# A change to a kernel

A Trainium2 kernel in raw Bass. Each change is traced through the code before it is run; then its result is given, and at the end why.

## The inputs

From the reference program:

~~~python
D_MODEL = 1024
BATCH = 1
SEQ = 256
DEPTH = 1
HEAD_DIM = 64
RWKV_HEADS = 12
RWKV_WIDTH = RWKV_HEADS * HEAD_DIM
DECAY_LORA = 64
ICLR_LORA = 64
GATE_LORA = 128
ATTN_GROUPS = ((128, 1), (512, 4), (2048, 16))
HEADS_PER_GROUP = 4
ATTN_HEADS = HEADS_PER_GROUP * len(ATTN_GROUPS)
ATTN_WIDTH = ATTN_HEADS * HEAD_DIM
ATTN_OUT_WIDTH = HEADS_PER_GROUP * HEAD_DIM
ATTN_BLOCK = 128
ROPE_THETA = 10000.0
D_FF = -(-8 * D_MODEL // (3 * 256)) * 256
SHIFT_WIDTH = 3 * RWKV_WIDTH + DECAY_LORA + ICLR_LORA + GATE_LORA
IN_WIDTH = SHIFT_WIDTH + 3 * ATTN_WIDTH + 2 * D_MODEL
NORM_EPS = 1e-6
GN_EPS = 64e-5
DEPTH_2 = 2
HEAD_DIM_2 = D_MODEL // 16
NSA_HEADS = 8
NSA_KV_GROUPS = 2
FOX_HEADS = 4
MOBA_HEADS = 4
MIX_WIDTH = (NSA_HEADS + FOX_HEADS + MOBA_HEADS) * HEAD_DIM_2
ROPE_DIM = HEAD_DIM_2 // 4
ROPE_THETA_2 = 500000.0
CMP_LEN = 32
CMP_STRIDE = 16
CMP_HIDDEN = 4 * HEAD_DIM_2
SLC_LEN = 64
SLC_TOPN = 8
WIN = 512
MOBA_BLOCK = 256
MOBA_TOPK = 3
QBLOCK = 128
def setup_inputs(seed=0):
    out = dict(first_inputs(seed))
    for name, value in second_inputs(seed + 1).items():
        if name != "x":
            out[name + "_2"] = value
    return out
def setup_inputs(seed=0):
    import zlib
    import numpy as np
    out = dict(_drawn_inputs(seed))
    spreads = {}
    factors = {'g_post_mix': 3.297,
     'w2': 8.0,
     'k_k': 3.583,
     'k_a': 2.856,
     'lnx_w': 4.956,
     'lnx_b': 8.0,
     'g_pre_ffn': 2.757,
     'g_post_ffn': 4.017,
     'norm_g_2': 3.259,
     'b_ada_2': 5.547,
     'fox_fbias_2': 64.0,
     'cmp_pos_2': 6.478}
    for name, (base, spread) in spreads.items():
        noise = np.random.default_rng([zlib.crc32(name.encode()), seed]).standard_normal(out[name].shape)
        drawn = base * np.exp(spread * noise) if base else spread * noise
        out[name] = __import__('jax').numpy.asarray(drawn.astype(out[name].dtype))
    for name, factor in factors.items():
        out[name] = (out[name] * factor).astype(out[name].dtype)
    return out
~~~

## The kernel

This version passes the check below. Parts that the changes do not touch are left out, as marked.

~~~python
import math
from contextlib import ExitStack
import numpy as np
import concourse.bass as bass
from concourse import mybir
F32 = mybir.dt.float32
F32R = mybir.dt.float32r
I32 = mybir.dt.int32
ACT = mybir.ActivationFunctionType
ALU = mybir.AluOpType
AX = mybir.AxisListType
P = 128
D = 1024
S = 256
NT = S // P
KD = D // P
# ... lines 17 to 19 left out
HD = 64
SCALE = HD ** -0.5
RW = 768
PAIRS = RW // P
# ... lines 24 to 53 left out
LAYER_AT, LAYER_N = columns(LAYER_WIDTHS)
IN2_WIDTHS = (512, 512, 512, 512, 512, 284)
IN2_AT = tuple(8 * sum(IN2_WIDTHS[:i]) for i in range(len(IN2_WIDTHS)))
def constants():
# ... lines 58 to 65 left out
    row, col = i[:, None], i[None, :]
# ... lines 67 to 117 left out
def rows_chunked(w):
    k, n = w.shape
    return np.ascontiguousarray(w.T.reshape(n // 512, 4, P, k).transpose(0, 2, 1, 3).reshape(n // 512, P, 4 * k))
def layout(inp):
# ... lines 122 to 130 left out
    layers = np.stack([np.concatenate([
        cols(g["b_ada_2"][l]), cols(g["norm_g_2"][l].reshape(-1)), np.broadcast_to(g["fox_fbias_2"][l][None], (P, 4)),
# ... lines 133 to 159 left out
    return {
        "const": const, "params": params, "layers": layers,
        "early": np.concatenate([np.concatenate([g["w2"][0], g["a2"][0]], 0), g["g2"][0], early], 1),
        "x": g["x"][0].reshape(NT, P, D).transpose(1, 0, 2).reshape(P, NT * D),
        "pos": g["positions_2"], "c": g["c"], "c_2": g["c_2"],
# ... lines 165 to 177 left out
G_GATES = G_MIX1 + 10
G_FFN1 = G_GATES + 8
# ... lines 180 to 183 left out
class Steps:
    def __init__(self, engine, sem):
        self.engine, self.sem, self.base, self.n = engine, sem, 0, 0
# ... lines 187 to 189 left out
    def settle(self):
        self.engine.wait_ge(self.sem, self.base + self.n)
# ... lines 192 to 195 left out
def build(nc, T, out):
    with ExitStack() as ctx:
# ... lines 198 to 205 left out
        hT = sb("hT", [P, KD, S])
        ring = sb("ring", [P, 2, SLOT])
        ring_down = sb("ring_down", [P, 2, 2 * D])
        scratch = sb("scratch", [P, 3072])
        act_t = scratch[:, 0:1024].rearrange("p (b k n) -> p b k n", b=2, k=2)
        silu = scratch[:, 1024:2048].rearrange("p (b n) -> p b n", b=2)
        fin = scratch[:, 2048:3072].rearrange("p (t n) -> p t n", t=2)
        row = sb("row", [P, D])
# ... lines 214 to 217 left out
        mod_gate = sb("mod_gate", [P, 3, KD])
        stat = sb("stat", [P, 48])
        cos2 = sb("cos2", [P, S])
        sin2 = sb("sin2", [P, S])
        raw = sb("raw", [P, 3, S + 2])
        pre = sb("pre", [P, 3, S])
        rot = sb("rot", [P, 2, S])
        now = sb("layer_now", [P, LAYER_N])
# ... lines 226 to 236 left out
        psum = ctx.enter_context(nc.psum_tensor("psum", [P, 8, 512], F32))
        bank = [psum[:, b, :] for b in range(8)]
        early = side = ring_down[:].rearrange("p b n -> p (b n)")
        lora = early[:, 0:2 * RW]
        def K(name, a=0, b=None):
            if name in EARLY_AT:
                at, w = EARLY_AT[name]
                return early[:, at + a:at + (w if b is None else b)]
            at, w = CONST_AT[name]
            return const[:, at + a:at + (w if b is None else b)]
        def PR(name, a=0, b=None):
            at, w = PARAM_AT[name]
            return params[:, at + a:at + (w if b is None else b)]
        def NOW(name, a=0, b=None):
            at, w = LAYER_AT[name]
            return now[:, at + a:at + (w if b is None else b)]
# ... lines 253 to 271 left out
        inv_ns = [a.rearrange("p (m n) -> p m n", m=8) for a in (inv_n, raw[:].rearrange("p a n -> p (a n)")[:, 0:512])]
# ... lines 273 to 278 left out
        sig, merged = arena[:, Z2:Z2 + 4096], arena[:, Z2 + 4096:Z2 + 6144]
# ... lines 280 to 282 left out
        cs = scratch[:, 0:512].rearrange("p (w n) -> p w n", w=2)
        decays = [a.rearrange("p (w c n) -> p w c n", w=2, c=4) for a in (scratch[:, 512:512 + 520], early[:, EARLY_N:EARLY_N + 520])]
        decay_inv = scratch[:, 1032:1544].rearrange("p (w n) -> p w n", w=2)
        kbuf = scratch[:, 1544:2056].rearrange("p (w n) -> p w n", w=2)
        bbuf = scratch[:, 2056:2568].rearrange("p (w n) -> p w n", w=2)
        pre_flat, rot_flat = pre[:].rearrange("p a n -> p (a n)"), rot[:].rearrange("p a n -> p (a n)")
        state = pre_flat[:, 0:384].rearrange("p (w c n) -> p w c n", w=2, c=3)
        trans = pre_flat[:, 384:640].rearrange("p (w c n) -> p w c n", w=2, c=2)
        krs = [[a.rearrange("p (h k n) -> p h k n", h=2, k=2) for a in pair]
# ... lines 292 to 297 stand in the diff
        (cm2, v2, gh, ghrep, kcmp, vblk, csm, cpt, f_pos, f_neg, g2sig, ftmp, cst, gt) = places(
            0, 4096, 1592, 64, 256, 16, 512, 256, 256, 256, 256, 48, 48, 64, P)
        o2 = arena[:, 12288:14336]
# ... lines 301 to 313 left out
        s_params, s_const, s_x, s_lora, s_layers, s_c, s_c2 = (sem(n + "_loaded") for n in ("params", "const", "x", "lora", "layers", "c", "c2"))
# ... lines 315 to 330 left out
        cm_full = sem("cm_full")
        cm_evac = sem("cm_evac")
# ... lines 333 to 417 left out
        gn_var = sem("gn_var")
        gn_ms = sem("gn_ms")
# ... lines 420 to 470 left out
        TG, _, _ = tiles(["sigmoid"] * 16, [sig[:, j * S:(j + 1) * S] for j in range(16)])
# ... lines 472 to 474 left out
        CM_G, CM_2 = len(T1), len(T1) + len(TG)
# ... lines 476 to 478 left out
        def since(base, k):
            return base + max(k, 0)
        def behind(base, k):
            return base + k if k > 0 else 0
# ... lines 483 to 494 left out
        NP = NU // 2
        LAST_OF_PAIR = {u[0]: i // 2 for i, u in enumerate(UNITS)}
        S_BANK, T_BANK, O_BANK = ((0, 1), (4, 5)), (7, 2), (3, 6)
# ... lines 498 to 500 left out
        def _(sp):
            sp.dma_start(params[:], T["params"]).then_inc(s_params, 16)
            released = [None, None]
            def load(g, src, release):
                if released[0]:
                    wait(sp, *released[0])
                n = src.shape[-1]
                sp.dma_start(ring[:, g % 2, 0:n], src).then_inc(slot_full[g % 2], 16)
                released[:] = [released[1], release]
            def ffn_split(g, f, done=None):
                up, dn = 2 * FC * f, FC * f
                def step(c, i=0):
                    sp.wait_ge(up_low, up + 2 * (c - 1) + 2 * i)
                    sp.dma_start(ring[:, (g + c) % 2], T["up"][FC * f + c + i]).then_inc(slot_full[(g + c) % 2], 16)
                    sp.wait_ge(dn_low, dn + c - 1 + i)
                    sp.dma_start(ring_down[:, c % 2], T["down"][FC * f + c + i]).then_inc(down_full[c % 2], 16)
                    if f < ADA_FFNS:
                        m = ADA_PER_FFN * f + c - 2
                        for q in range(4):
                            sp.wait_ge(apart_used, 32 + 4 * (m - 1) + q + 1 + 4 * i)
                            sp.dma_start(ada_slot[:, q], T["ada"][ADA1_CHUNKS + m + i, :, q * D:(q + 1) * D]).then_inc(apart_full[q], 16)
                for c in range(2):
                    load(g + c, T["up"][FC * f + c], (up_low, up + 2 * (c + 1)))
                wait(sp, down_done, FC * f)
                if done is not None:
                    sp.wait_ge(bank_full, done)
                for c in range(2):
                    sp.dma_start(ring_down[:, c], T["down"][FC * f + c]).then_inc(down_full[c], 16)
                with sp.Fori(0, FC - 3, 2) as i:
# ... lines 530 to 533 left out
            sp.dma_start(c_row, T["c"].broadcast_to([P, D])).then_inc(s_c, 16)
            load(0, T["ada"][0], (ada_used, 1))
            load(1, T["ada"][1], (ada_used, 2))
            sp.dma_start(x[:], T["x"].rearrange("p (t n) -> p t n", t=NT)).then_inc(s_x, 16)
            sp.dma_start(const[:], T["const"]).then_inc(s_const, 16)
            load(2, T["ada"][2], (ada_used, 3))
            load(3, T["ada"][3], (ada_used, 4))
            g = G_MIX1
            for c in range(8):
                load(g + c, T["in1"][c], (cm_full, 4 * (c + 1)))
                for s in range(4):
                    wait(sp, apart_used, 4 * c + s - 3)
                    sp.dma_start(ada_tile[:, s], T["ada"][FIRST + c, :, s * D:(s + 1) * D]).then_inc(apart_full[s], 16)
                if c == 2:
                    sp.dma_start(early[:, 0:EARLY_N], T["early"]).then_inc(s_lora, 16)
                    sp.dma_start(c2_row[:], T["c_2"].broadcast_to([P, D])).then_inc(s_c2, 16)
            load(g + 8, T["in1"][8], (tm_full, 2))
            load(g + 9, T["in1_v"], (tm_full, 4))
# ... lines 552 to 561 stand in the diff
            for c in range(2):
                load(g + 5 + c, T["w_a"][c], (ym_full, 8 + 4 * (c + 1)))
            load(g + 7, T["w_out"][0], (bank_full, 3))
            ffn_split(G_FFN1, 0, DONE_MIX1 + 4)
            for l in range(LAYERS):
# ... lines 567 to 569 left out
                for c, part in enumerate(IN2_ORDER):
                    a, w = IN2_AT[part], 8 * IN2_WIDTHS[part]
                    used = (cm_full, 48 + 16 * l + 4 * (part + 1)) if part < 4 else (tm_full, 4 + 4 * l + 2 * (part - 3))
                    load(g + c, T["in2"][l, :, a:a + w], used)
                    if c == 1:
                        sp.wait_ge(down_done, FC * (2 + 2 * l))
                        sp.dma_start(side, T["cmp1"][2 * l + 1]).then_inc(side_loaded, 16)
                        sp.wait_ge(apart_used, 32 + 4 * ADA_PER_FFN * (2 * l + 2))
                        sp.dma_start(cmp_side, T["cmp1"][2 * l]).then_inc(cmp_loaded, 16)
                sp.wait_ge(cmp_full, l + 1)
                sp.dma_start(side, T["w_out2"][2 * l + 1]).then_inc(side_loaded, 16)
                load(g + 6, T["w_out2"][2 * l], (bank_full, DONE_MIX2 + PER_LAYER_DONE * l + 3))
                sp.wait_ge(o_ready, 8 * (l + 1))
                sp.dma_start(now[:], T["layers"][l + 1]).then_inc(s_layers, 16)
                ffn_split(g + MIX2_CHUNKS, 2 + 2 * l, DONE_MIX2 + PER_LAYER_DONE * l + 4)
            sp.wait_ge(s_layers, 16 * (LAYERS + 1))
            for t in range(NT):
                sp.wait_ge(y_ready, t + 1)
                sp.dma_start(out[:, t], xn[:, t]).then_inc(s_out, 16)
            sp.wait_ge(s_out, 16 * NT)
        @block.tensor
        def _(pe):
            mm = pe.matmul
            def chunk(g, more=0):
                pe.wait_ge(slot_full[g % 2], full_count(g, more))
                return up_slot(g)
# ... lines 596 to 601 left out
            def gate_row(n, column, part=range(KD)):
                if part[0] == 0:
                    wait(pe, fin_read, 4 * n)
                for k in part:
                    last = mm(bank[2 + k // 4][:, (k % 4) * P:(k % 4 + 1) * P], column[:, k:k + 1].broadcast_to([P, P]), ident,
                              start=True, stop=True)
                if part[-1] == KD - 1:
                    last.then_inc(row_full, 1)
            def hand_over(n, column, mods, behind_ffn):
# ... lines 611 to 613 left out
                gate_row(n, column, range(6))
# ... lines 615 to 617 left out
                gate_row(n, column, range(6, KD))
# ... lines 619 to 621 left out
            def ffn_split(f, n):
                def up_first():
                    def block(h, terms, last_term=False):
                        for j in range(4):
                            dst = bank[4 + j // 2][:, (j % 2) * S:(j % 2 + 1) * S]
                            for k in range(4):
                                a, kt_ = slice(k * 512 + j * P, k * 512 + j * P + P), 4 * h + k
                                for n, (w, r) in enumerate(terms):
                                    last = mm(dst, w[:, h, a], r[:, kt_], start=(kt_ == 0 and j % 2 == 0 and n == 0 and not last_term and h == 0 and w is up_hi),
# ... lines 631 to 644 left out
                def up(c, i=0):
# ... lines 646 to 650 left out
                    for h in range(2):
                        pe.wait_ge(up_low, 2 * FC * f + 2 * c + h + 1 + 2 * i)
                        for j in range(4):
                            dst = bank[4 + 2 * (c % 2) + j // 2][:, (j % 2) * S:(j % 2 + 1) * S]
                            for k in range(4):
                                a, kt_ = slice(k * 512 + j * P, k * 512 + j * P + P), 4 * h + k
                                mm(dst, up_hi[:, h, a], h_hi[:, kt_], start=(kt_ == 0 and j % 2 == 0), stop=False, skip_group_check=True)
                                mm(dst, up_hi[:, h, a], h_lo[:, kt_], start=False, stop=False, skip_group_check=True)
                                last = mm(dst, up_lo[:, h, a], h_hi[:, kt_], start=False, stop=(kt_ == KD - 1), skip_group_check=True)
# ... lines 660 to 680 left out
                    down(1, i)
                    up(3, i)
                    down(2, i)
# ... lines 684 to 694 stand in the diff
                kind, q, r, _ = table[j]
                if r is None:
                    return
                pe.wait_ge(cm_evac, base + j + 1)
                wait(pe, rope_used, since(rbase, r - 1))
                mm(bank[6 + r % 2][:, 0:S], K(kind), raw[:, q % 3, 1:S + 1], start=True, stop=True).then_inc(rope_full, 1)
            def channel_major(g, table, base, rbase):
                for j in range(len(table)):
                    if j % 4 == 0:
                        w = chunk(g + j // 4)
                    tile(table, base, j, w)
                    if j:
                        rotate(table, base, rbase, j - 1)
                    if table is T1 and j == KK_SUMMED:
                        pe.wait_ge(sq_ready, 1)
                        for n in range(3):
                            last = mm(bank[n], K("blockones"), norm_kk[:, n * 512:(n + 1) * 512], start=True, stop=True)
                        last.then_inc(kn_full, 1)
                rotate(table, base, rbase, len(table) - 1)
            def token_half(w, width, b, t):
                for k in range(KD):
                    last = mm(bank[b][:, 0:width], hT[:, k, t * P:(t + 1) * P], w[:, k * width:(k + 1) * width],
                              start=(k == 0), stop=(k == KD - 1))
                last.then_inc(tm_full, 1)
            def token_major(g, width, banks):
                w = chunk(g)
                for t in range(NT):
                    token_half(w, width, banks[t], t)
            def project(g, lhs, sides):
                w0 = chunk(g)
                pe.wait_ge(side_loaded, 16 * sides)
                for t in range(NT):
                    for h, w in enumerate((w0, side)):
# ... lines 728 to 733 stand in the diff
                def qk(i):
                    wait(pe, s1_max, i)
                    for g, (tile, h, _) in enumerate(heads(i)):
                        q, k = qk1[h, tile * S:(tile + 1) * S], qk1[h, (6 + tile) * S:(7 + tile) * S]
                        mm(bank[4 + g][:, 0:P], q[:, 0:P], k[:, 0:P], start=True, stop=True)
                        last = mm(bank[4 + g][:, P:P + S], q[:, P:S], k, start=True, stop=True)
                    last.then_inc(s1_full, 1)
                pe.wait_ge(cm_out, Q1)
# ... lines 742 to 747 stand in the diff
                    for g in range(3):
                        b = bank[(7, 2, 1)[g]]
                        for n in range(3):
                            last = pe.transpose(b[:, n * P:(n + 1) * P], p1[:, i % 2, g, n * P:(n + 1) * P], ident)
# ... lines 752 to 758 stand in the diff
                        mm(dst, v1[:, 0, vc:vc + HD], pt1[:, g, 0:S], start=(g == 0), stop=False, skip_group_check=True)
# ... lines 760 to 765 stand in the diff
                for w in range(PAIRS):
                    wait(pe, lr_ready, w - 1)
                    b0, b1 = bank[4 + 2 * (w % 2)], bank[5 + 2 * (w % 2)]
                    c = slice(w * P, (w + 1) * P)
                    mm(b0[:, 0:S], lora[0:64, c], shifted[0:64, 18 * S:19 * S], start=True, stop=True)
# ... lines 771 to 776 stand in the diff
                    w, u, kr = 2 * ps + lp, 4 * ps + n, krs[ps % 2][n // 2]
                    pe.wait_ge(pool_prep, w + 1)
                    pe.wait_ge(dve_prep, w + 1)
                    wait(pe, tr_ready, u)
# ... lines 781 to 808 left out
                def levels(ps):
                    for j in range(len(LEVELS)):
# ... lines 811 to 821 left out
                        if ps < PAIRS // 2 - 1 and j >= 3:
# ... lines 823 to 852 left out
                def tail(ps):
# ... lines 854 to 861 left out
                    if ps < PAIRS // 2 - 1:
# ... lines 863 to 866 left out
                    for kind in range(3):
                        for lp in range(2):
                            for c, z, t in ((0, 0, None), (1, 0, 128), (2, 128, 256)):
                                for e in range(2):
# ... lines 871 to 873 left out
                                    dst = b[:, z + lp * HD:z + (lp + 1) * HD]
                                    if kind == 0:
                                        mm(dst, kp, vv, start=(lp == 0 and c < 2), stop=False, skip_group_check=True)
                                    elif kind == 1:
                                        mm(dst, bp, nw[rows, m, 0:HD], start=False, stop=True, skip_group_check=True)
                                    elif t is not None:
                                        last = mm(b[:, t + lp * HD:t + (lp + 1) * HD], nw[rows, m, HD:P], bp, start=False, stop=True, skip_group_check=True)
                    last.then_inc(zt_full, 1)
                    if ps < PAIRS // 2 - 1:
# ... lines 883 to 899 left out
                                at = (2 * lp + c // 2) * C
                                last = mm(bank[2 + c % 2][half(e), at:at + C], state[half(e), lp, c - 1], krp[lp][half(e), c // 2, 1, half(c % 2)],
                                          start=False, stop=True, skip_group_check=True)
# ... lines 903 to 908 stand in the diff
                pe.wait_ge(pass_done, PAIRS // 2)
# ... lines 910 to 919 stand in the diff
                for n in range(16):
                    if n >= 8 and n % 4 == 0:
                        w = chunk(G_GATES + 5 + (n - 8) // 4)
                    if n == 8:
                        pe.wait_ge(gn_ready, PAIRS)
# ... lines 925 to 932 left out
            def mixer2(l):
                n = 3 + 3 * l
                g = G_LAYER + PER_LAYER * l + FC
                base, qbase, rbase, U = CM_2 + 16 * l, Q1 + Q2 * l, R1 + R2 * l, NP * l
                wait_ht(n)
                def tiles_of(part, w, *js):
                    for j in js:
                        tile(T2, base, j, w)
                        if j % 4:
                            rotate(T2, base, rbase, j - 1)
                w = chunk(g + IN2_ORDER.index(0))
                tiles_of(0, w, 0, 1, 2, 3)
                w = chunk(g + IN2_ORDER.index(4))
                token_half(w, 512, 4, 0)
                rotate(T2, base, rbase, 3)
# ... lines 948 to 953 left out
                w = chunk(g + IN2_ORDER.index(5))
# ... lines 955 to 967 left out
                w = chunk(g + IN2_ORDER.index(1))
# ... lines 969 to 987 left out
                w = chunk(g + IN2_ORDER.index(2))
                tiles_of(2, w, 8)
                rotate(T2, base, rbase, 7)
# ... lines 991 to 1000 left out
                w = chunk(g + IN2_ORDER.index(3))
# ... lines 1002 to 1007 left out
                def qk(p):
# ... lines 1009 to 1011 left out
                    if p == 1:
                        pe.wait_ge(cm_evac, base + 16)
# ... lines 1014 to 1017 left out
                    for qs, ks, at in ((slice(0, P), slice(0, P), 0), (slice(P, S), slice(0, S), P)):
                        width = ks.stop - ks.start
                        both = [(bank[S_BANK[p % 2][u[1]]][:, at:at + width], half(u[1]), u) for u in UNITS[2 * p:2 * p + 2]]
                        for dst, h, (_, _, qt, ktile, _, _, fox) in both:
                            last = mm(dst, cm2[h, qt * S:(qt + 1) * S][:, qs], cm2[h, ktile * S:(ktile + 1) * S][:, ks],
                                      start=True, stop=(fox is None), skip_group_check=True)
                        if both[0][2][6] is not None:
                            for dst, h, u in both:
                                pick = K("fox_row", u[6], u[6] + 1)[h]
                                mm(dst, pick.broadcast_to([HD, P]), f_neg[h, ks], start=False, stop=False, skip_group_check=True)
                            for dst, h, u in both:
                                pick = K("fox_row", u[6], u[6] + 1)[h]
                                last = mm(dst, f_pos[h, qs], pick.broadcast_to([HD, width]), start=False, stop=True, skip_group_check=True)
# ... lines 1031 to 1039 left out
                def pv(p):
# ... lines 1041 to 1043 left out
                    dst = bank[O_BANK[pair % 2]]
                    if first:
                        wait(pe, o_ready, behind(8 * l, pair - 1))
                        if gate is not None:
                            pe.wait_ge(cpt_ready, l + 1)
                            for e in range(2):
                                mm(dst[half(e), 0:S], vblk[:, pair + 4 * e], cpt, start=True, stop=False, skip_group_check=True)
                    for e in range(2):
                        pe.wait_ge(t_ready[e], U + p + 1)
                    for a, b, t in ((0, S, 0), (P, S, 1)):
                        for e in range(2):
                            u, vc = (2 * p + e) % 4, UNITS[2 * p + e][4]
                            src = pt[:, u, 0:S] if t == 0 else pt[:, u, S:S + P]
                            last = mm(dst[half(e), a:b], v2[:, t, vc:vc + HD], src, start=(first and gate is None and t == 0), stop=(final and t == 1),
                                      skip_group_check=True)
                    last.then_inc(pv_full, 1)
                for i in range(NP + 3):
                    if i < NP:
                        qk(i)
                    if i == 0:
                        rotate(T2, base, rbase, 15)
# ... lines 1065 to 1077 left out
            channel_major(G_MIX1, T1, 0, 0)
            pe.wait_ge(kn_clamped, 1)
            token_major(G_MIX1 + 8, 512, (0, 1))
# ... lines 1081 to 1089 stand in the diff
            project(G_GATES + 7, lambda k, t: merged[:, k * S + t * P:k * S + (t + 1) * P], 1)
            hand_over(1, mod_gate[:, 1], 2, False)
            ffn_split(0, 1)
            for l in range(LAYERS):
                hand_over(2 + 3 * l, mod_gate[:, 0], 3 + 2 * l, True)
                ffn_split(1 + 2 * l, 2 + 3 * l)
                hand_over(3 + 3 * l, mod_gate[:, 1], 4 + 2 * l, True)
                mixer2(l)
                hand_over(4 + 3 * l, mod_gate[:, 2], 4 + 2 * l, False)
                ffn_split(2 + 2 * l, 4 + 3 * l)
            gate_row(8, PR("final_g"))
        @block.scalar
        def _(act):
            f = F = act.activation
            def to_row(n):
                act.wait_ge(row_full, n + 1)
                f(row[:], psum[:, 2:4, :].rearrange("p b n -> p (b n)"), ACT.Copy).then_inc(row_ready, 1)
            def high_up(f, g, c, h, i=0):
# ... lines 1108 to 1110 left out
                F(up_hi[:, h], ring[:, (g + c) % 2, h * 2048:(h + 1) * 2048], ACT.Copy).then_inc(up_high, 1)
            def high_down(f, c, i=0):
# ... lines 1113 to 1117 left out
                F(up_hi[:, 1] if c == FC - 1 else dn_hi, ring_down[:, c % 2], ACT.Copy).then_inc(dn_high, 1)
            def ffn_split(f, g, following=None):
                def one(c, i=0):
                    if c < FC - 1:
                        high_up(f, g, c + 1, 0, i)
                    elif following is not None:
# ... lines 1124 to 1137 left out
            def norm(n, sub, mods=None, rows=True, split_of=None):
# ... lines 1139 to 1154 left out
                def modulated(dst, t):
                    for k in range(4):
                        last = f(dst[:, k, t * P:(t + 1) * P], bank[6 + t][:, k * P:(k + 1) * P], ACT.Identity,
                                 bias=mod[:, 24 * sub + k:24 * sub + k + 1], scale=mod_scale[:, sub, k:k + 1])
                    return last
                for t in range(NT):
                    act.wait_ge(ht_full, 4 * n + 2 * t + 1)
                    last = modulated(hT if split_of is None else h_hi, t)
                last.then_inc(ht_act, 1)
                if split_of is not None:
                    high_up(*split_of, 0, 1)
                    for t in range(NT):
                        modulated(hT, t).then_inc(ht_plain, 1)
                if n:
                    to_row(n)
            def channel_major(table, base, qbase, part=range(64)):
                for j, (kind, q, _, dest) in enumerate(table):
                    if j not in part:
                        continue
                    act.wait_ge(cm_full, base + j + 1)
                    if q is not None:
                        wait(act, cm_out, since(qbase, q - 2))
                        dest = raw[:, q % 3, 1:S + 1]
                    f(dest, bank[4 + j % 2][:, 0:S], ACT.Sigmoid if kind == "sigmoid" else ACT.Copy).then_inc(cm_evac, 1)
                    if table is T1 and j == KK_ROOT:
                        act.wait_ge(kn_clamped, 1)
                        f(norm_kk, norm_kk, ACT.Sqrt).then_inc(kn_sqrt, 1)
            def rms_of_output(n, done, downs=None):
                f(stat[:, 31:32], K("ones", 0, 1), ACT.Sqrt)
                for t in range(NT):
                    for j in (2 * t, 2 * t + 1):
                        if j == 3 and downs is not None:
                            act.wait_ge(down_done, downs)
                        else:
                            act.wait_ge(bank_full, done + j + 1)
                        f(xn_flat[:, j * 512:(j + 1) * 512], bank[j], ACT.Square, accum_out=stat[:, 8 + j:9 + j]).then_inc(fss_ready, 1)
# ... lines 1191 to 1196 stand in the diff
                    c = 2 * (i % 2)
                    for q, (a, b) in enumerate(((0, P), (P, 384))):
                        last = f(p1[:, i % 2, :, a:b], p1[:, i % 2, :, a:b], ACT.Exp, bias=nb[:, c + q:c + q + 1], scale=SCALE,
                                 accum_out=rs[:, c + q:c + q + 1])
                    last.then_inc(s1_exp, 1)
                exps(0)
# ... lines 1203 to 1208 stand in the diff
            def rwkv():
# ... lines 1210 to 1216 stand in the diff
                    f(sgw[:, c], b0[:, 0:S], ACT.Sigmoid, bias=PR("w0", w, w + 1))
                    f(iclr[:, c], b1[:, 0:S], ACT.Sigmoid, bias=PR("a0", w, w + 1))
                    f(gate1[:, c], b0[:, S:2 * S], ACT.Copy).then_inc(lr_ready, 1)
# ... lines 1220 to 1225 left out
                def turned(ps, n):
                    act.wait_ge(tr_full, 4 * ps + n + 1)
                    f(vkbs[ps % 2][:, n].rearrange("p k n -> p (k n)"), bank[6][:, 0:384], ACT.Copy)
                    f(avks[ps % 2][:, 2 * n:2 * n + 2, HD:P], bank[6][:, 384:512].rearrange("p (e n) -> p e n", e=2), ACT.Copy).then_inc(tr_ready, 1)
# ... lines 1230 to 1239 stand in the diff
                        for lp in range(2):
                            q = (ps * len(LEVELS) + j) * 2 + lp
                            act.wait_ge(w_full, q + 1)
                            wait(act, p_full, q - 1)
                            f(inv_w[:, 4 * lp:4 * lp + 4].rearrange("p m n -> p (m n)"), bank[lp][:, 0:S], ACT.Copy).then_inc(w_ready, 1)
# ... lines 1245 to 1250 left out
                    for lp in range(2):
                        act.wait_ge(nw_full, 2 * ps + lp + 1)
                        f(nw[:, 4 * lp:4 * lp + 4].rearrange("p m n -> p (m n)"), bank[lp], ACT.Copy, scale=-1.0).then_inc(nw_ready, 1)
# ... lines 1254 to 1256 left out
                    for step, z in ((0, 0), (1, 128)):
                        act.wait_ge(m_full, 2 * ps + step + 1)
                        f(state[:, :, step + 1], bank[1 - step][:, z:z + 128].rearrange("p (w n) -> p w n", w=2), ACT.Copy).then_inc(m_ready, 1)
# ... lines 1260 to 1265 stand in the diff
                base, qbase, U = CM_2 + 16 * l, Q1 + Q2 * l, NP * l
                channel_major(T2, base, qbase, range(0, 4))
                for i, (c0, c1) in enumerate(((0, 512), (512, 796))):
                    for t in range(NT):
                        act.wait_ge(tm_full, 4 + 4 * l + 2 * i + t + 1)
                        f(v2[:, t, c0:c1], bank[4 + 2 * i + t][:, 0:c1 - c0], ACT.Copy).then_inc(tm_ready, 1)
# ... lines 1272 to 1279 left out
                channel_major(T2, base, qbase, range(4, 11))
                act.wait_ge(cs_sub, l + 1)
                f(csm, csm, ACT.Exp, scale=SCALE).then_inc(cs_exp, 1)
                channel_major(T2, base, qbase, range(11, 14))
                act.wait_ge(cst_full, l + 1)
                f(cpt, bank[0][:, 0:S], ACT.Copy).then_inc(cpt_ready, 1)
                channel_major(T2, base, qbase, range(14, 16))
                for i in range(NP + 4):
# ... lines 1288 to 1295 left out
                    if 2 <= i < NP + 2:
# ... lines 1297 to 1299 left out
                        f(pt[:, (2 * p + 1) % 4], bank[T_BANK[1]][:, 0:384], ACT.Copy).then_inc(t_ready[1], 1)
                    for pair, p in LAST_OF_PAIR.items():
                        if p + 4 == i:
                            act.wait_ge(pv_full, U + p + 1)
                            f(o2[:, pair * S:(pair + 1) * S], bank[O_BANK[pair % 2]][:, 0:S], ACT.Copy).then_inc(o_ready, 1)
# ... lines 1305 to 1309 left out
            channel_major(T1, 0, 0)
            for i in range(4):
                act.wait_ge(tm_full, i + 1)
                a, b = ((0, 512), (512, 768))[i // 2]
                f(v1[:, i % 2, a:b], bank[i][:, 0:b - a], ACT.Copy).then_inc(tm_ready, 1)
            act.wait_ge(s_c2, 16)
# ... lines 1316 to 1323 stand in the diff
            act.wait_ge(ym_full, 16)
            high_up(0, G_FFN1, 0, 0)
            rms_of_output(0, DONE_MIX1)
# ... lines 1327 to 1341 left out
        def _(dve):
            v = Steps(dve, dve_step)
            tt, ts, stt = dve.tensor_tensor, dve.tensor_scalar, dve.scalar_tensor_tensor
            mod3 = mod[:].rearrange("p (s j k) -> p s j k", s=3, j=3)
            def angles():
                turn_hi = 6.28125
# ... lines 1348 to 1353 stand in the diff
                v(ts(ang, posf, K("inv_freq2"), None, ALU.mult))
                v.settle()
                for dst, quarter in ((sin2, 0.0), (cos2, 0.25)):
# ... lines 1357 to 1368 left out
                    last = ts(dst[:], posf, math.pi, -math.pi, ALU.min, ALU.max)
# ... lines 1370 to 1393 left out
            def ffn_split(f, g, n, mods, following=None):
# ... lines 1395 to 1416 left out
                tt(h_lo[:, 4:8], hT[:, 4:8], h_hi[:, 4:8].bitcast(F32), ALU.subtract).then_inc(h_low_last, 1)
# ... lines 1418 to 1423 left out
                if mods is not None:
                    mods()
                if following is not None:
# ... lines 1427 to 1436 left out
            def modulate(n, sub, split):
                def modulated(dst, t):
                    for k in range(4, 8):
                        last = ts(dst[:, k, t * P:(t + 1) * P], bank[t][:, (k - 4) * P:(k - 3) * P], mod_scale[:, sub, k:k + 1],
                                  mod[:, 24 * sub + k:24 * sub + k + 1], ALU.mult, ALU.add)
                    return last
                for t in range(NT):
                    dve.wait_ge(ht_full, 4 * n + 2 * t + 2)
                    last = modulated(h_hi if split else hT, t)
                last.then_inc(ht_dve, 1)
                if split:
                    modulated(hT, 0)
                    v(modulated(hT, 1))
                    for t in range(NT):
                        c = slice(t * P, (t + 1) * P)
                        dve.wait_ge(ht_plain, 2 * split_index(n) + t + 1)
                        tt(h_lo[:, 0:4, c], hT[:, 0:4, c], h_hi[:, 0:4, c].bitcast(F32), ALU.subtract).then_inc(h_low, 1)
            def quarter(n, j, done, rms, downs=None):
                if j == 3 and downs is not None:
# ... lines 1456 to 1460 left out
                r = row[:, (j % 2) * 512:(j % 2 + 1) * 512]
# ... lines 1462 to 1466 left out
                if j % 2:
                    dve.wait_ge(fin_read, 4 * n + j + 1)
                    dve.wait_ge(x_ready, 4 * n + j)
                    dst = x[:, j // 2, 512:D]
                    tt(dst, dst, fin[:, 1], ALU.add).then_inc(x_ready, 1)
# ... lines 1472 to 1477 left out
            def hand_over(n, done, rms, sub, split, downs=None):
# ... lines 1479 to 1487 left out
                if downs is None:
                    normed(n + 1, 0)
                quarter(n, 3, done, rms, downs)
                if downs is not None:
                    normed(n + 1, 0)
                mean_square(n + 1, 1)
                if sub is None:
# ... lines 1495 to 1497 left out
            def kk_norms(j):
                if j == KK_SCALED:
                    dve.wait_ge(cm_out, 12)
                    for w in range(PAIRS):
# ... lines 1502 to 1510 left out
            def channel_major(table, base, qbase, rbase, part=range(64)):
                for j, (kind, q, r, dest) in enumerate(table):
                    if j not in part:
                        continue
                    if kind == "shift":
                        dve.wait_ge(cm_pre, q + 1)
                        stt(dest, pre[:, q % 3], PR("mu", j, j + 1), raw[:, q % 3, 1:S + 1], ALU.mult, ALU.add).then_inc(cm_out, 1)
                    elif r is not None:
                        sin = K("sin1") if kind == "rope1" else sin2[:]
                        if kind == "rope2":
                            dve.wait_ge(trig_ready, 1)
                        dve.wait_ge(rope_full, rbase + r + 1)
                        tt(rot[:, r % 2], bank[6 + r % 2][:, 0:S], sin, ALU.mult).then_inc(rope_used, 1)
                        dve.wait_ge(rope_used, rbase + r + 1)
                        dve.wait_ge(cm_pre, qbase + q + 1)
                        tt(dest, rot[:, r % 2], pre[:, q % 3], ALU.add).then_inc(cm_out, 1)
                    if table is T1:
                        ada_beside(j)
                        kk_norms(j)
            def masked_max(dst, scores, mask, out):
                return dve.tensor_tensor_reduce(out=dst, in0=scores, in1=mask, scale=1.0, scalar=-3e38, op0=ALU.add, op1=ALU.max, accum_out=out)
# ... lines 1532 to 1556 left out
            def rwkv():
# ... lines 1558 to 1578 left out
                def products(ps, lp):
# ... lines 1580 to 1582 left out
                    tt(by_chunk(kbuf[:, lp]), by_chunk(kt[:, lp]), decay[:, lp, :, C:C + 1].broadcast_to([P, 4, C]), ALU.mult).then_inc(dve_prep, 1)
# ... lines 1584 to 1653 left out
                dve.wait_ge(gn_var, 1)
                ts(sq, psum[:, 5:8].rearrange("p b n -> p (b n)"), 1.0 / HD, GN_EPS, ALU.mult, ALU.add).then_inc(gn_ms, 1)
# ... lines 1656 to 1664 left out
            def merge():
                dve.wait_ge(cm_evac, CM_G + 16)
                for n in range(16):
                    dve.wait_ge(ym_full, n + 1)
                    if n < 8:
                        tt(merged[:, n * S:(n + 1) * S], bank[4 + n % 2][:, 0:S], sig[:, (8 + n) * S:(9 + n) * S], ALU.mult).then_inc(ym_read, 1)
                    else:
                        j = n - 8
                        wait(dve, ym_ready, j - 1)
                        tt(ytmp[:, n % 2], bank[4 + n % 2][:, 0:S], sig[:, j * S:(j + 1) * S], ALU.mult).then_inc(ym_read, 1)
            def mod_first(l):
                dve.wait_ge(sums_kept, ADA_PER_FFN * (2 * l + 1))
                dve.wait_ge(s_layers, 16 * (l + 1))
# ... lines 1678 to 1680 left out
                ts(mod_gate[:, 0], mod3[:, 0, 2], 0.5, None, ALU.mult).then_inc(mod_ready, 1)
                dve.wait_ge(mod_ready, 3 + 2 * l)
            def mod_rest(l):
# ... lines 1684 to 1688 left out
                dve.tensor_copy(mod_gate[:, 1], mod3[:, 1, 2]).then_inc(mod_ready, 1)
                dve.wait_ge(mod_ready, 4 + 2 * l)
            def mixer2(l):
                base, qbase, rbase, U = CM_2 + 16 * l, Q1 + Q2 * l, R1 + R2 * l, NP * l
                channel_major(T2, base, qbase, rbase, range(0, 4))
                dve.wait_ge(swap_full, l + 1)
                dve.wait_ge(cm_evac, base + 2)
                dve.wait_ge(pool_zb, 1)
                for i in range(2):
                    for par in range(2):
                        h = half(par)
                        for g in range(2):
                            z = cm2[h, i * S:(i + 1) * S] if g == par else bank[i][h, 0:S]
                            pos = NOW("cmp_pos", 16 * i, 16 * i + 16)[h]
# ... lines 1703 to 1754 left out
                tt(csm3, csm3, cst[:, 0:16].unsqueeze(2).broadcast_to([P, 16, 16]), ALU.subtract).then_inc(cs_sub, 1)
# ... lines 1756 to 1766 left out
                tt(csm3, csm3, cst[:, 48:64].unsqueeze(2).broadcast_to([P, 16, 16]), ALU.mult).then_inc(cs_prob, 1)
# ... lines 1768 to 1814 left out
            tt(mod_gate[:, 0:2], mod3[:, 0:2, 2], PR("g_post").rearrange("p (s k) -> p s k", s=2), ALU.mult).then_inc(mod_ready, 1)
# ... lines 1816 to 1839 left out
            for t in range(NT):
# ... lines 1841 to 1843 left out
                stt(xn[:, t], x[:, t], stat[:, 6 + t:7 + t], row[:], ALU.mult, ALU.mult).then_inc(y_ready, 1)
        @block.gpsimd
        def _(pool):
            g = Steps(pool, pool_step)
            tt, ts = pool.tensor_tensor, pool.tensor_scalar
            def channel_major(table, base, qbase):
                for j, (kind, q, _, _) in enumerate(table):
                    if q is None:
                        continue
                    pool.wait_ge(cm_evac, base + j + 1)
                    wait(pool, cm_out, since(qbase, q - 2))
                    if kind == "shift":
                        tt(pre[:, q % 3], raw[:, q % 3, 0:S], raw[:, q % 3, 1:S + 1], ALU.subtract).then_inc(cm_pre, 1)
                    else:
                        if kind == "rope2":
                            pool.wait_ge(trig_ready, 1)
                        cos = K("cos1") if kind == "rope1" else cos2[:]
                        tt(pre[:, q % 3], raw[:, q % 3, 1:S + 1], cos, ALU.mult).then_inc(cm_pre, 1)
                    if table is T1 and j == KK_SQUARED:
                        pool.wait_ge(kk0_ready, 1)
                        tt(norm_kk, kk, kk, ALU.mult).then_inc(sq_ready, 1)
                    if table is T1 and j == KK_DONE:
                        pool.wait_ge(kn_rec, 3)
                        tt(kk, kk, norm_kk, ALU.mult).then_inc(kk_ready, 1)
# ... lines 1868 to 1878 left out
            def rwkv():
# ... lines 1880 to 1895 left out
                def carried(ps, lp):
                    decay = decays[ps % 2]
                    g.settle()
                    tt(by_chunk(bbuf[:, lp]), by_chunk(bt[:, lp]), decay[:, lp, :, C:C + 1].broadcast_to([P, 4, C]), ALU.mult).then_inc(pool_prep, 1)
                def first_y(ps, n):
# ... lines 1901 to 1904 left out
                    tt(y, y, K("ident_stack").unsqueeze(1).broadcast_to([P, 2, C]), ALU.add).then_inc(y0_ready, 1)
# ... lines 1906 to 1946 left out
            pool.memset(raw[:], 0.0).then_inc(raw_zero, 1)
# ... lines 1948 to 1972 left out
def program(nc, arrays):
    T = {n: nc.dram_tensor(f"in_{n}", a.shape, mybir.dt.from_np(a.dtype), kind="ExternalInput").ap() for n, a in arrays.items()}
# ... lines 1975 to 1984 left out
~~~

## The check

Each version is built for the chip and then run in the instruction-level simulator with its race detector on. The run must end, and the outputs must be finite and agree with the reference within bounds. A version can fail by a data race, a semaphore race, a deadlock, NaN or inf, wrong values, a read of memory that it has not written, or a refusal by the build. The simulator fills memory that was never written with NaN and refuses most reads of bytes that still belong to an earlier tile.

## Change 1, to the kernel above

~~~diff
--- before.py
+++ after.py
@@ -292,6 +292,8 @@
                for pair in ((kr0[:, 0:512], kr0[:, 512:1024]), (xn_flat[:, 1536:2048], rot_flat))]
         ada_tile = arena[:, 18304:22400].rearrange("p (b n) -> p b n", b=4)
         c_row = arena[:, 22400:23424]
+        raw_all = raw[:].rearrange("p a n -> p (a n)")
+        gate_raw = [row[:, j * S:(j + 1) * S] for j in range(4)] + [cos2[:], sin2[:], raw_all[:, 512:512 + S], scratch[:, 2568:2568 + S]]
         ada_slot = arena[:, 19712:23808].rearrange("p (b n) -> p b n", b=4)
         posf, ang, turns, pos_i = places(20000, S, S, S, S)
         pos_i = pos_i.bitcast(I32)
@@ -552,10 +554,9 @@
             g = G_GATES
             for c in range(4):
                 load(g + c, T["gates1"][c], (cm_full, 32 + 4 * (c + 1)))
-                if c == 1:
-                    sp.wait_ge(gn_var, 1)
-                    sp.dma_start(pos_i, T["pos"].broadcast_to([P, S])).then_inc(s_lora, 16)
-                    sp.dma_start(now[:], T["layers"][0]).then_inc(s_layers, 16)
+            sp.wait_ge(gn_var, 1)
+            sp.dma_start(pos_i, T["pos"].broadcast_to([P, S])).then_inc(s_lora, 16)
+            sp.dma_start(now[:], T["layers"][0]).then_inc(s_layers, 16)
             load(g + 4, T["w_b"], (ym_full, 8))
             sp.wait_ge(pass_done, PAIRS // 2)
             sp.dma_start(side, T["w_out"][1]).then_inc(side_loaded, 16)
@@ -684,11 +685,11 @@
                 up(FC - 1)
                 down(FC - 2)
                 down(FC - 1)
-            def tile(table, base, j, w):
+            def tile(table, base, j, w, dst=None):
                 wait(pe, cm_evac, since(base, j - 1))
                 n = j % 4
                 for k in range(KD):
-                    last = mm(bank[4 + j % 2][:, 0:S], w[:, k * 512 + n * P:k * 512 + n * P + P], hT[:, k, :],
+                    last = mm(bank[4 + j % 2][:, 0:S] if dst is None else dst, w[:, k * 512 + n * P:k * 512 + n * P + P], hT[:, k, :],
                               start=(k == 0), stop=(k == KD - 1))
                 last.then_inc(cm_full, 1)
             def rotate(table, base, rbase, j):
@@ -728,6 +729,12 @@
                         for k in range(KD):
                             last = mm(bank[2 * t + h], lhs(k, t), w[:, k * 512:(k + 1) * 512], start=(k == 0), stop=(k == KD - 1))
                         last.then_inc(bank_full, 1)
+            def early_gate(j):
+                if j % 4 == 0:
+                    early_gate.w = chunk(G_GATES + j // 4)
+                if j != 1:
+                    pe.wait_ge(cm_evac, CM_G + j)
+                tile(TG, CM_G, j, early_gate.w, bank[3 if j == 1 else 0][:, 0:S])
             def attention1():
                 def heads(i):
                     return [((4 * g + i) // 2, half(i % 2), (4 * g + i) * HD) for g in range(3)]
@@ -742,6 +749,8 @@
                 pe.wait_ge(tm_ready, 4)
                 qk(0)
                 qk(1)
+                early_gate(0)
+                early_gate(1)
                 for i in range(4):
                     pe.wait_ge(s1_prob, i + 1)
                     wait(pe, s1_tr, 3 * i)
@@ -752,7 +761,11 @@
                         last.then_inc(s1_t, 1)
                     if i < 2:
                         qk(i + 2)
+                    if i == 2:
+                        early_gate(2)
                     pe.wait_ge(s1_tr, 3 * i + 3)
+                    if i == 0:
+                        pe.wait_ge(cm_evac, CM_G + 2)
                     dst = bank[3][half(i % 2), (i // 2) * S:(i // 2 + 1) * S]
                     wait(pe, s1_o, i)
                     for g, (_, _, vc) in enumerate(heads(i)):
@@ -760,6 +773,7 @@
                         last = mm(dst[:, P:S], v1[:, 1, vc:vc + HD], pt1[:, g, S:S + P], start=False, stop=(g == 2), skip_group_check=True)
                     last.then_inc(s1_pv, 1)
             def rwkv():
+                early_gate(3)
                 pe.wait_ge(lr_in, 1)
                 pe.wait_ge(s1_o, 4)
                 pe.wait_ge(s_lora, 16)
@@ -771,6 +785,8 @@
                     mm(b1[:, 0:S], lora[64:128, c], shifted[64:128, 18 * S:19 * S], start=True, stop=True)
                     mm(b0[:, S:2 * S], lora[:, RW + w * P:RW + (w + 1) * P], shifted[:, 19 * S:20 * S],
                        start=True, stop=True).then_inc(lr_full, 1)
+                    if w % 2:
+                        early_gate(4 + w // 2)
                 pe.wait_ge(lr_ready, PAIRS)
                 def unit(ps, n):
                     lp, h = n // 2, n % 2
@@ -903,6 +919,9 @@
                     last.then_inc(yc_full, 1)
                 for n in range(4):
                     unit(0, n)
+                    if n == 1:
+                        early_gate(7)
+                pe.wait_ge(cm_evac, CM_G + 8)
                 for ps in range(PAIRS // 2):
                     levels(ps)
                     tail(ps)
@@ -910,10 +929,18 @@
                 for n in range(3):
                     last = mm(bank[n], K("blockones"), ymix[:, n * 512:(n + 1) * 512], start=True, stop=True)
                 last.then_inc(gn_mu, 1)
+                w = chunk(G_GATES + 2)
+                tile(TG, CM_G, 8, w)
                 pe.wait_ge(gn_sq, 1)
                 for n in range(3):
                     last = mm(bank[5 + n], K("blockones"), sq[:, n * 512:(n + 1) * 512], start=True, stop=True)
                 last.then_inc(gn_var, 1)
+                gate_row(0, mod_gate[:, 0])
+                pe.wait_ge(gn_ms, 1)
+                for j in range(9, 16):
+                    if j == 12:
+                        w = chunk(G_GATES + 3)
+                    tile(TG, CM_G, j, w)
             def merge():
                 w = chunk(G_GATES + 4)
                 pe.wait_ge(cm_evac, CM_G + 16)
@@ -1081,9 +1108,6 @@
             token_major(G_MIX1 + 9, 256, (2, 3))
             attention1()
             rwkv()
-            pe.wait_ge(gn_ms, 1)
-            gate_row(0, mod_gate[:, 0])
-            channel_major(G_GATES, TG, CM_G, 0)
             merge()
             pe.wait_ge(ym_ready, 8)
             pe.wait_ge(row_ready, 1)
@@ -1191,6 +1215,9 @@
                     act.wait_ge(fss_ready, 4 * n + 2 * t + 2)
                     act.wait_ge(fms_ready, 2 * n + t + 1)
                     f(stat[:, 14 + t:15 + t], stat[:, 9 + 2 * t:10 + 2 * t], ACT.Sqrt, bias=stat[:, 12 + t:13 + t], scale=1.0 / D).then_inc(fsd_ready, 1)
+            def early_gate(j):
+                act.wait_ge(cm_full, CM_G + j + 1)
+                f(gate_raw[j], bank[3 if j == 1 else 0][:, 0:S], ACT.Copy).then_inc(cm_evac, 1)
             def attention1():
                 def exps(i):
                     act.wait_ge(s1_max, i + 1)
@@ -1203,6 +1230,11 @@
                 for i in range(4):
                     if i < 3:
                         exps(i + 1)
+                    if i == 0:
+                        early_gate(0)
+                        early_gate(1)
+                    if i == 2:
+                        early_gate(2)
                     act.wait_ge(s1_pv, i + 1)
                     c = slice((i // 2) * S, (i // 2 + 1) * S)
                     f(o1[half(i % 2), c], bank[3][half(i % 2), c], ACT.Copy).then_inc(s1_o, 1)
@@ -1210,7 +1242,8 @@
                 act.wait_ge(cm_out, SHIFT_TILES)
                 f(shifted[0:64, 18 * S:19 * S], shifted[0:64, 18 * S:19 * S], ACT.Tanh)
                 f(shifted[:, 19 * S:20 * S], shifted[:, 19 * S:20 * S], ACT.Sigmoid).then_inc(lr_in, 1)
-                for w in range(PAIRS):
+                early_gate(3)
+                def low_rank(w):
                     act.wait_ge(lr_full, w + 1)
                     b0, b1 = bank[4 + 2 * (w % 2)], bank[5 + 2 * (w % 2)]
                     c = slice(w * S, (w + 1) * S)
@@ -1230,10 +1263,19 @@
                 def av(ps):
                     act.wait_ge(av_full, ps + 1)
                     f(avks[ps % 2][:, :, 0:HD], bank[6].rearrange("p (m n) -> p m n", m=8), ACT.Copy).then_inc(av_ready, 1)
+                for w in range(2):
+                    low_rank(w)
                 for lp in range(2):
                     decays_of(0, lp)
+                early_gate(4)
+                for w in range(2, PAIRS):
+                    low_rank(w)
+                    if w % 2:
+                        early_gate(4 + w // 2)
                 for n in range(4):
                     turned(0, n)
+                    if n == 1:
+                        early_gate(7)
                 for ps in range(PAIRS // 2):
                     beside = ps < PAIRS // 2 - 1
                     for j in range(len(LEVELS)):
@@ -1260,6 +1302,9 @@
                     act.wait_ge(yc_full, ps + 1)
                     f(ymix[:, ps * 512:(ps + 1) * 512].rearrange("p (w r n) -> p r w n", r=2, n=C),
                       psum[:, 2:4, 0:S].rearrange("p r (w n) -> p r w n", n=C), ACT.Copy).then_inc(pass_done, 1)
+                for j in range(8):
+                    f(sig[:, j * S:(j + 1) * S], gate_raw[j], ACT.Sigmoid)
+                channel_major(TG, CM_G, 0, (8,))
                 act.wait_ge(gn_ms, 1)
                 f(sq, sq, ACT.Sqrt).then_inc(gn_sd, 1)
             def mixer2(l):
@@ -1316,8 +1361,9 @@
             f(c2_row[:], c2_row[:], ACT.Silu).then_inc(c_ready, 1)
             attention1()
             rwkv()
+            act.wait_ge(cm_evac, CM_G + 9)
             to_row(0)
-            channel_major(TG, CM_G, 0)
+            channel_major(TG, CM_G, 0, range(9, 16))
             act.wait_ge(ang_ready, 1)
             f(sin2[:], sin2[:], ACT.Sin)
             f(cos2[:], cos2[:], ACT.Sin).then_inc(trig_ready, 1)
@@ -1348,6 +1394,7 @@
                 turn_lo = 2 * math.pi - turn_hi
                 magic = 1.5 * 2.0 ** 23
                 dve.wait_ge(s_lora, 32)
+                dve.wait_ge(cm_evac, CM_G + 9)
                 m = turns
                 v(dve.tensor_copy(posf, pos_i))
                 v.settle()
~~~

### Trace

1. Hunks in order.
- `gate_raw` names eight [128,256] views: four in `row`, then `cos2`, `sin2`, raw columns 512:768, scratch 2568:2824.
- SP moves the `gn_var` wait and the pos and `now` DMAs behind all four gate loads.
- `tile` gains `dst`.
- PE `early_gate` uses bank 0, or bank 3 for j=1. It is called in attention (0, 1, 2), at the start of rwkv (3), in the low-rank loop (4, 5, 6) and after `unit(0,1)` (7).
- PE's end of rwkv runs tile 8, then `gate_row(0)` before the `gn_ms` wait, then tiles 9 to 15. The old calls outside are removed.
- ACT copies each tile out, hoists `decays_of(0, lp)` between low-rank trips, applies eight sigmoids late and evacuates tile 8 itself.
- ACT waits before `to_row(0)`; DVE waits in `angles`.

2. Gate loads. The in1 loads use `cm_full` releases up to 32, and the gates use `32 + 4 * (c + 1)`, so CM_G is 32. Load G_GATES+0 waits for `tm_full` 2 and +1 for `tm_full` 4, both produced by the token-major calls before attention. Load +2 waits for `cm_full` 36, given by early gate 3; load +3 waits for 40, given by gate 7. Only then does SP wait for `gn_var`. Could SP block a chunk that PE needs before `gn_var`? Tile 8 needs +2, whose load is issued before that wait. Load +4 waits for 44, which is tile 11, fed by the already loaded +2. No cycle. Had the wait stayed at c == 1, chunk +2 would have been stuck behind it; the move is needed.

3. The `s_lora` count. The early DMA gives 16 and pos gives 32, and pos is still issued only after `gn_var`. PE's wait for 16 and DVE's for 32 keep their meaning.

4. Attention, PE against ACT. PE issues qk(0), qk(1), gate 0 (waits `cm_evac` 32) and gate 1 (its inner `tile` wait is 32). ACT runs exps(0), exps(1), gate 0, gate 1, then waits for `s1_pv` 1. exps(1) needs `s1_max` 2, and qk(1) is already out. At i=0 PE transposes, issues qk(2), waits for `s1_tr` 3 and then `cm_evac` 34. ACT reaches 34 without needing pv, so this closes. At i=2 PE issues gate 2 behind `cm_evac` 34; ACT runs exps(3), which needs qk(3) from i=1, then gate 2, then `s1_pv` 3. PE issues pv(2) after the gate. No cycle.

5. Banks in attention. Scores use 4, 5, 6, transposes 7, 2, 1, pv 3. Bank 0 is outside these. Banks 0 and 3 were last filled by token-major tiles, read by ACT up to `tm_ready` 4, which PE waits for. Bank 3 goes from gate 1 to pv behind `cm_evac` 34, and the start flag clears the bank's bits as the Trainium skill states for `first_mm`. Gate 2 reuses bank 0 behind `cm_evac` 34, which implies gate 0 was read.

6. Low-rank loop. PE gate 3 waits for 35, given by ACT's gate 2. ACT reads gate 3 right after `lr_in`; PE needs `lr_in` only later. PE w=1 is followed by gate 4 (waits for 36), w=3 by gate 5 (37), w=5 by gate 6 (38). ACT runs low_rank(0), low_rank(1), decays_of(0,0) and (0,1), gate 4, low_rank 2 and 3, gate 5, low_rank 4 and 5, gate 6. PE's trips w=2 and w=3 need `lr_ready` 1 and 2, available. Gate 5 needs `cm_evac` 37, which follows the decays.

7. Can `decays_of(0, lp)` wait for something that needs `lr_ready` above 2? If it did, ACT would sit ahead of low_rank(2) for ever. Its body and the opening of the DVE and Pool rwkv are left out. The names are per pair (`cs` with w=2, `decays[ps % 2]`), and pass 0 concerns pairs 0 and 1, whose low-rank results exist at that point. Nothing printed shows a cycle, but this stays the open point.

8. Gate 7. PE issues unit(0,0), unit(0,1), gate 7 (waits for 39, from ACT's gate 6). ACT runs turned(0,0), turned(0,1), then gate 7. unit(0,2) waits for `tr_ready` 2, already given by the turned copies. Banks 0 and 1 belong to `w_full` in levels; PE waits for `cm_evac` 40 before levels. Later units are issued beside the levels, so they would not use bank 0; the unit's lines are left out.

9. Lifetimes of `gate_raw`. `row` is next written by `to_row(0)`, on ACT behind `cm_evac` 41. ACT is strict FIFO, and the evacuation of tile 8 follows the sigmoid reads, so its increment stands behind them. `cos2` and `sin2` are next written by `angles`, behind the new DVE wait for 41. Raw holds 774 columns; `inv_ns` takes 0:512, gate 6 takes 512:768, inside and disjoint. T1's raw readers are done because PE passed `cm_out` Q1 before any gate. The zero columns are overwritten, but later raw reads are rope ones, `1:S+1`, after fresh ACT writes. `bbuf` ends at 2568, where gate 7 begins; `fin` overlaps only at hand-over, long after.

10. `sig` written earlier. The old writes followed `gn_ms`; the new ones follow ACT's last `pass_done` copy. Who might still read those arena bytes? Arrays needed after `gn_ms` (ymix, sq, gate1) could not overlap `sig` before either, because tiles 0 and on were written while the norm finished. The pass operands feed matmuls that precede the last `yc_full`, which ACT waited for. A DVE or Pool read of an overlapping buffer in that window would be in lines left out; none is printed.

11. End of rwkv. Tile 8 goes to bank 4 after `pass_done` 3, and ACT reads `bank[4 + 8 % 2]`, which matches. PE then waits for `gn_sq`; the variance goes to banks 5 to 7. `gate_row(0)` writes banks 2 and 3: bank 2 held the mean. Is the mean still being read? `gn_sq` announces squares for the variance, which follow the subtraction of the mean; bank 3's last reader was the yc copy behind `pass_done`. Its `mod_gate` is written by DVE at a printed line whose position among the calls is not all printed; it stands in the initial sequence before the final loop, and `dve_prep` waits also order PE behind DVE's earlier work. Tile 9 writes bank 5 only after `gn_ms`, DVE's read of banks 5 to 7. This is the riskiest bank and is closed.

12. ACT's tail: eight sigmoids, tile 8, `gn_ms`, Sqrt, then `to_row(0)`, for which `row_full` comes before PE's `gn_ms` wait; then tiles 9 to 15. PE tile 10 waits for 41 before reusing bank 4. Merge waits for 48, and TG gives 16 in all. Increments on `cm_full` come from PE alone and on `cm_evac` from ACT alone, so the counts are monotonic.

13. Weighing. All printed orders close. The remaining doubts are the hoisted `decays_of` (a hang if its producers want all pairs) and unseen aliases of `row`, `cos2` or `sig` (a race). The riskiest new access, `angles` over `cos2` and `sin2`, is closed by `dve.wait_ge(cm_evac, CM_G + 9)`. The forecast is a pass.

Verdict before the run: it passes the check (chance of passing: 75 in 100).

### Result

The version passed the check. It also gave the right result on a Trainium2 chip.

## Why change 1 passed

A near version failed with a data race:

~~~text
PsumBankConflict: PSUM bank conflict (core 0): Activation READ(psum) and the earlier PE WRITE(psum) both use PSUM bank 0, partitions 0-31, and nothing orders them: the earlier instruction is PE instruction #347 and engine Activation is only synchronized with PE instructions through #339.
Prior Instruction I-1224 :  PE Matmult out=[dt.float32@psum_set+256:[[4096, 128], [1, 256]]] in=[dt.float32@hT_set+1792:[[2048, 128], [1, 256]], dt.float32@ring_set+3712:[[8192, 128], [1, 128]]] start_tensor_calc=False stop_tensor_calc=True tile_size=(128, 128) tile_position=(0, 0)  update:S[cm_full]++1
[cut]
~~~

From that version to this one:

~~~diff
--- before.py
+++ after.py
@@ -733,5 +733,7 @@
                 if j % 4 == 0:
                     early_gate.w = chunk(G_GATES + j // 4)
-                tile(TG, CM_G, j, early_gate.w, bank[0][:, (j % 2) * S:(j % 2 + 1) * S])
+                if j != 1:
+                    pe.wait_ge(cm_evac, CM_G + j)
+                tile(TG, CM_G, j, early_gate.w, bank[3 if j == 1 else 0][:, 0:S])
             def attention1():
                 def heads(i):
@@ -763,4 +765,6 @@
                         early_gate(2)
                     pe.wait_ge(s1_tr, 3 * i + 3)
+                    if i == 0:
+                        pe.wait_ge(cm_evac, CM_G + 2)
                     dst = bank[3][half(i % 2), (i // 2) * S:(i // 2 + 1) * S]
                     wait(pe, s1_o, i)
@@ -1214,5 +1218,5 @@
             def early_gate(j):
                 act.wait_ge(cm_full, CM_G + j + 1)
-                f(gate_raw[j], bank[0][:, (j % 2) * S:(j % 2 + 1) * S], ACT.Copy).then_inc(cm_evac, 1)
+                f(gate_raw[j], bank[3 if j == 1 else 0][:, 0:S], ACT.Copy).then_inc(cm_evac, 1)
             def attention1():
                 def exps(i):
@@ -1358,4 +1362,5 @@
             attention1()
             rwkv()
+            act.wait_ge(cm_evac, CM_G + 9)
             to_row(0)
             channel_major(TG, CM_G, 0, range(9, 16))
~~~

The risk lies in the early tiles' PSUM banks. The inner wait of `tile`, `since(base, j - 1)`, lets tile j start once tile j-2 is evacuated, which suits two alternating banks.

The near version put the tiles in alternate halves of bank 0. Gate 1 then waited only for `cm_evac` 32, which gate 0 also needs, so PE could write one half while ACT copied the other.

The message fits: its write is at `psum_set+256` with `update:S[cm_full]++1`, and ACT is ordered only through PE #339, eight matmuls before #347. That is one tile, so the pair is likely gate 1's last matmul and ACT's copy of gate 0. The message does not name the read's tile.

The rule is in the message and in the Trainium skill's PSUM page: two engines collide per bank and quadrant, disjoint columns included.

Here `bank[3 if j == 1 else 0]` separates gates 0 and 1. `pe.wait_ge(cm_evac, CM_G + j)` makes each later tile wait for its predecessor's copy. At i = 0 `pe.wait_ge(cm_evac, CM_G + 2)` keeps pv out of bank 3 until gate 1 is read. The added ACT wait before `to_row(0)` concerns `row`, not this bank.

The trace in hindsight. The forecast was right. Step 5 decided it: bank 0 for gates 0 and 2, bank 3 for gate 1, each reuse behind `cm_evac` 34. Step 13 ranked `angles` as the riskiest access, whereas the near run broke in bank 0.

Step 8 is false in "Later units are issued beside the levels": in `for n in range(4)`, units 2 and 3 of pass 0 are issued after gate 7 and before `pe.wait_ge(cm_evac, CM_G + 8)`. Their banks are in left-out lines.

Steps 7, 8, 10 and part of 11 (the mean's last reader, the place of the `mod_gate` write) rested on left-out lines. The pass settles step 7's hang and the alias races for the simulated run. The semaphore counts 32 to 48 recount correctly.

To carry over. When matmul tiles are moved from two alternating PSUM banks into one, check that each write waits for the previous tile's copy, because a wait two tiles back and disjoint columns do not prevent a bank conflict.
